# A change to a kernel

A Trainium2 kernel in Tile. Each change is traced through the code before it is run; then its result is given, and at the end why.

## The inputs

From the reference program:

~~~python
D_MODEL = 1024
BATCH = 1
SEQ = 512
DEPTH = 1
CHUNK = 128
A_GROUPS = 8
A_WIDTH = 1024
A_GROUP_DIM = A_WIDTH // A_GROUPS
N_HEADS = 8
N_KV_HEADS = 2
HEAD_DIM = 128
IDX_HEADS = 8
IDX_DIM = 64
TOPK_MAX = 256
Q_BLOCK = 128
ROPE_THETA = 500000.0
ROT_DIM = HEAD_DIM // 4
IDX_ROT_DIM = IDX_DIM // 4
D_FF = -(-8 * D_MODEL // (3 * 256)) * 256
EPS = 1e-6
NEG_INF = -1e30
IN_SIZES = (A_WIDTH, A_WIDTH, N_HEADS * HEAD_DIM, N_KV_HEADS * HEAD_DIM,
            N_KV_HEADS * HEAD_DIM, IDX_HEADS * IDX_DIM, IDX_DIM, IDX_HEADS,
            D_MODEL, D_MODEL)
IN_COLS = sum(IN_SIZES)
kernel_name = "hybrid_gated_gmlp_dsa_block"
_drawn_inputs = setup_inputs
def setup_inputs(seed: int = 0) -> dict:
    key = jax.random.key(seed)
    ks = jax.random.split(key, 24)
    f32 = jnp.float32
    nrm = lambda k_, shape, scale: jax.random.normal(k_, shape, f32) * scale
    d = D_MODEL
    x = jax.random.normal(ks[0], (BATCH, SEQ, d), f32)
    c = jax.random.normal(ks[1], (BATCH, d), f32)
    offset = jax.random.randint(ks[2], (BATCH, 1), 0, 1024, dtype=jnp.int32)
    positions = offset + jnp.arange(SEQ, dtype=jnp.int32)[None, :]
    return {
        "x": x,
        "c": c,
        "positions": positions,
        "w_ada": nrm(ks[3], (DEPTH, d, 6 * d), 0.5 * d ** -0.5),
        "b_ada": nrm(ks[4], (DEPTH, 6 * d), 0.02),
        "norm1_g": 1.0 + nrm(ks[5], (DEPTH, d), 0.02),
        "w_in": nrm(ks[6], (DEPTH, d, IN_COLS), d ** -0.5),
        "gmlp_ln_g": 1.0 + nrm(ks[7], (DEPTH, A_WIDTH), 0.02),
        "gmlp_ln_b": nrm(ks[8], (DEPTH, A_WIDTH), 0.02),
        "gmlp_w_s": nrm(ks[9], (DEPTH, A_GROUPS, CHUNK, CHUNK), 0.5 * CHUNK ** -0.5),
        "gmlp_b_s": 1.0 + nrm(ks[10], (DEPTH, A_GROUPS, CHUNK), 0.02),
        "idx_k_ln_g": 1.0 + nrm(ks[11], (DEPTH, IDX_DIM), 0.02),
        "idx_k_ln_b": nrm(ks[12], (DEPTH, IDX_DIM), 0.02),
        "w_proj_a": nrm(ks[13], (DEPTH, A_WIDTH, d), A_WIDTH ** -0.5),
        "w_proj_b": nrm(ks[14], (DEPTH, N_HEADS * HEAD_DIM, d), (N_HEADS * HEAD_DIM) ** -0.5),
        "w_out": nrm(ks[15], (DEPTH, d, d), d ** -0.5),
        "norm2_g": 1.0 + nrm(ks[16], (DEPTH, d), 0.02),
        "w_ffn_in": nrm(ks[17], (DEPTH, d, 2 * D_FF), d ** -0.5),
        "w_ffn_out": nrm(ks[18], (DEPTH, D_FF, d), D_FF ** -0.5),
        "final_norm_g": 1.0 + nrm(ks[19], (d,), 0.02),
    }
def setup_inputs(seed=0):
    import zlib
    import numpy as np
    out = dict(_drawn_inputs(seed))
    spreads = {}
    factors = {'b_ada': 2.858,
     'norm1_g': 8.0,
     'gmlp_ln_g': 8.0,
     'gmlp_ln_b': 8.0,
     'gmlp_b_s': 8.0,
     'idx_k_ln_g': 8.0,
     'idx_k_ln_b': 8.0,
     'norm2_g': 8.0,
     'final_norm_g': 2.837}
    for name, (base, spread) in spreads.items():
        noise = np.random.default_rng([zlib.crc32(name.encode()), seed]).standard_normal(out[name].shape)
        drawn = base * np.exp(spread * noise) if base else spread * noise
        out[name] = __import__('jax').numpy.asarray(drawn.astype(out[name].dtype))
    for name, factor in factors.items():
        out[name] = (out[name] * factor).astype(out[name].dtype)
    return out
~~~

## The kernel

This version passes the check below. Parts that the changes do not touch are left out, as marked.

~~~python
import math
from collections import deque
from contextlib import ExitStack
import concourse.bass as bass
import concourse.tile as tile
from concourse import mybir
from concourse._compat import with_exitstack
F32 = mybir.dt.float32
F32R = mybir.dt.float32r
I32 = mybir.dt.int32
AF = mybir.ActivationFunctionType
OP = mybir.AluOpType
AX = mybir.AxisListType
S = 512
D = 1024
# ... lines 16 to 24 left out
def _plan():
# ... lines 26 to 30 left out
    return {
        "w_in": [(k, 1, ((3072, 256), (2048, 512))) for k in range(8)]
# ... lines 33 to 45 left out
def block_kernel(ctx: ExitStack, tc: tile.TileContext, x, x_t, w_in,
# ... lines 47 to 49 left out
    T, V, A, P, SY = nc.tensor, nc.vector, nc.scalar, nc.gpsimd, nc.sync
    ctx.enter_context(tc.manual_schedule())
    tiny = ctx.enter_context(tc.tile_pool(name="tiny", bufs=1))
    base = ctx.enter_context(tc.tile_pool(name="base", bufs=1))
    psum = ctx.enter_context(tc.tile_pool(name="psum", bufs=1, space=bass.MemoryType.PSUM))
# ... lines 55 to 58 left out
        at, o = {}, 0
# ... lines 60 to 64 left out
    w_in, w_ffn_in, w_ffn_out = (packed(*a) for a in ((w_in, "w_in"), (w_ffn_in, "w_ffn_in"), (w_ffn_out, "w_ffn_out")))
    w_pa, w_pb, w_o = (packed(*a) for a in ((w_proj_a, "w_proj_a"), (w_proj_b, "w_proj_b"), (w_out, "w_out")))
    HOME = {f"S2_{k}": 192 * (1 - k % 2) for k in range(8)} | {"E2": 0, "E3": 192, "E4": 0, "E7": 192, "E1": 0}
    def at_line(pool, tag, dims, dt, name, off=0):
# ... lines 69 to 71 left out
        o = (off - HOME.get(tag, 0)) % 256 // 4
# ... lines 73 to 91 left out
    def add_w(src, kts, c0, n, lo=None, where=None):
        stream.append(dict(kind="w", src=src, kts=kts, c0=c0, n=n, lo=lo or V, where=where))
        wseq.append(len(stream) - 1)
        return len(stream) - 1
    def add_m(dma, fn, early=False, mid=True, deep=1):
        stream.append(dict(kind="m", fn=fn, dma=dma, early=early, mid=not early and mid, deep=deep))
        return len(stream) - 1
    def issue(i):
        e = stream[i]
        if e["kind"] == "m" and e["early"]:
            k = mrot[0]
            mrot[0] += 1
            raw = s2pair(k % 8, F32).rearrange("p a n -> p (a n)")
        elif i in last_raw:
            raw = last_raw[i]()
        elif e["kind"] == "m" and e["mid"]:
            k = e["mid"]
            raw = (vmid if k == "L" else mid).tile([128, 1024], F32, name="mraw", tag=k, bufs=1)
        else:
            raw = base.tile([128, 1024], F32, name="raw", tag="raw", bufs=RAWB)
        e["raw"] = raw
        if e["kind"] == "m":
            e["dma"](raw)
            return
        k0, nk, n = e["kts"][0], len(e["kts"]), e["n"]
        e["view"] = lambda t: t[:, :nk * n].rearrange("p (j n) -> p j n", j=nk)
        SY.dma_start(raw[:, :nk * n], e["src"](k0, nk, e["c0"] if isinstance(e["c0"], tuple) else ((e["c0"], n),)))
        if i in W1[2:7]:
            load_xt(W1.index(i) + 1)
# ... lines 121 to 140 left out
    def ensure(upto):
        upto = min(upto, len(stream) - 1, st["limit"] - 1)
        while True:
            for i in range(st["prep"], min(st["prep"] + 16, len(stream), st["limit"])):
                if "raw" in stream[i]:
                    continue
                if room(i):
                    issue(i)
# ... lines 149 to 154 left out
    def room(i):
# ... lines 156 to 161 left out
        if e["kind"] == "m" and e["mid"]:
            return len(pend) <= e["deep"] or e["mid"] in ("L", "k_hi") and len(pend) == 2 and pend[0]["kind"] != pend[1]["kind"]
        return sum(p["kind"] == "w" or not (p["early"] or p["mid"]) for p in pend) < RAWB
    def get(i, ahead=2):
        k = wseq.index(i)
        asked[0] += 1
        flush_rows(1)
        ensure(wseq[min(k + ahead, len(wseq) - 1)])
        return chunk[i]
# ... lines 171 to 178 left out
    mid = mid_stack.enter_context(tc.tile_pool(name="mid", bufs=1))
# ... lines 180 to 188 left out
    base.tile([128, 16], F32, name="fill")
    def s2pair(k, dt=F32R, name="s2"):
        return at_line(base, f"S2_{k}", (2, S), dt, f"{name}{k}")
    G1 = tiny.tile([128, 2, 8], F32, name="G1")
# ... lines 193 to 199 left out
    def flush_rows(age):
        while part_sum and part_sum[0][0] + age <= asked[0]:
            part_sum.pop(0)[1]()
    def mod_row(s, kt):
# ... lines 204 to 208 left out
        scale, init = ((1.0, bsh1), (n1c[:, k], bsc1), (1.0, bsh2), (n2c[:, k], bsc2), (1.0, bg1), (1.0, bg2))[s]
        whole = s > 1 or kt
        parts = [slice(0, D)] if whole else [slice(0, 512), slice(512, D)]
        sums = [init[:, k], o] if whole else [init[:, k], half_sum[:, s:s + 1], o]
        def dma(raw):
            for c in list(parts):
                SY.dma_start(raw[:, c], w_shsc[s * D + kt * 128:s * D + (kt + 1) * 128, c])
        def fn(raw, n=2):
            for c in [parts.pop(0) for _ in range(min(n, len(parts)))]:
                V.tensor_tensor_reduce(out=raw[:, c], in0=raw[:, c], in1=(csb if s > 1 else pc)[:, c], scale=scale,
                                       scalar=sums.pop(0), op0=OP.mult, op1=OP.add, accum_out=sums[0])
        return dma, fn
    def gate_out(g):
        V.transpose(gturn, gcol)
        rows = grow[g].rearrange("o (k b j) -> (o k) b j", b=4, j=32)
        for b in range(4):
            SY.dma_start(rows[:, b], gturn[32 * b + 8 * g:32 * b + 8 * g + 8])
    def gate_in(g):
        SY.dma_start(gate_b[1 + g], grow[g][0].partition_broadcast(128))
    gacc = dram.tile([128, D], F32, name="gacc")
    def gate1_row(kt):
        def dma(raw):
            SY.dma_start(raw, w_shsc[4 * D + kt * 128:4 * D + (kt + 1) * 128])
        def add(raw):
            if kt:
                P.dma_start(gacc, raw, accum_op=OP.add)
            else:
                P.dma_start(gacc, raw)
            if kt == 7:
                t0 = tick[0]
                for k, fn in ((2, lambda: gate_fold(64)), (4, lambda: gate_fold(32)), (6, gate_load), (8, gate_sum),
                              (8, lambda: gate_out(0)), (11, lambda: gate_in(0))):
                    sec_done.append((t0 + k, fn))
        def fn(raw):
            A.activation(raw, raw, AF.Copy, scale=ccol[:, kt:kt + 1])
            part_sum.append((asked[0], lambda: add(raw)))
        return dma, fn
    def gate_fold(n):
        P.dma_start(gacc[:n], gacc[n:2 * n], max_dma_last_dim=4096, accum_op=OP.add)
    def gate_load():
        gt.append(base.tile([128, 8, 32], F32, name="gt", tag="acc", bufs=2))
        for q in range(4):
            SY.dma_start(gt[0][32 * q:32 * q + 32], gacc[:32].rearrange("i (k q j) -> q i k j", q=4, j=32)[q])
    def gate_sum():
        t = base.tile([128, 8, 32], F32, name="gt", tag="acc", bufs=2)
        V.transpose(t.rearrange("p k j -> p (k j)"), gt[0].rearrange("p k j -> p (k j)"))
        V.tensor_reduce(gcol[:, 0:8], t, op=OP.add, axis=AX.X)
        V.tensor_add(gcol[:, 0:8], gcol[:, 0:8], bg1)
    def group(src, c0, n=256, K=8, mods=None, pool=False, where=None, nm=1, mraw="A2", deep=1):
        ids = []
        for k0 in range(0, K, 4):
            ids.append(add_w(src, list(range(k0, min(K, k0 + 4))), c0, n,
                             P if pool == 2 or pool and k0 % 8 == 0 else V, where.pop(0) if where else None))
            for _ in range(nm if isinstance(nm, int) else nm[k0 // 4]):
                m = next(mods, None) if mods is not None else None
                if m is not None:
                    add_m(*m, mid=mods is mm_ and (mraw.pop(0) if isinstance(mraw, list) else mraw), deep=deep)
        return ids
    W1M, W1 = [], []
    mods1 = [iter([mod_row(0, kt), mod_row(1, kt)]) for kt in range(8)]
    for c in "00w11w22w33w44w55w66w77w":
        if c == "w":
            W1.append(add_w(w_in, [len(W1)], ((3072, 256), (2048, 512)), 768, "later"))
        else:
            W1M.append(add_m(*next(mods1[int(c)]), True))
    W_Q = [group(w_in, 3584 + 256 * g) for g in range(2)]
    W_VKI = [add_w(w_in, kts, ((3328, 256), (4096, 72)), 328) for kts in ([0, 1, 2], [3, 4, 5], [6, 7])]
    W_Q += [group(w_in, 2048 + 256 * g) for g in range(2, 4)]
    def mods_mid():
        for k in (0, -1, 1, -2, 2, -3, 3, 4, 5, -4, 6, -5, 7):
            yield gate1_row(k) if k >= 0 else mod_row(2, -1 - k)
        for s, k0 in ((2, 5), (3, 0)):
            for kt in range(k0, 8):
                yield mod_row(s, kt)
    mm_ = mods_mid()
    W_GA, W_PA = {}, {}
    row_home = ["G1", "A2", "L", "A2", "G1", "G2", "L", "A1", "A2", "G1", "G2", "L", "G1"]
    for kind, g in (("a", 0), ("a", 1), ("p", 0), ("p", 1), ("a", 2), ("p", 2), ("a", 3), ("p", 3)):
        if kind == "a":
            W_GA[g] = group(w_in, 4168 + 256 * g, pool=2 * (g > 1), mods=mm_, nm=(1, int(g != 2)), mraw=row_home, deep=1 + int(g > 1))
# ... lines 289 to 298 stand in the diff
    mg = [mod_row(5, kt) for kt in range(8)]
    wh = ["E5", "E1", "E0", "E6"]
    W_F = [group(w_ffn_in, c, where=wh) for c in (0, DFF)]
    st["limit"] = len(stream)
    wsum = {n: dram.tile([11 * 128, 512], F32, name=f"wsum{n}") for n in (1, 2, 3, 4)}
    W_Z = {}
    def wsum_at(n, c):
        k = 1 + (c < 5)
        return wsum[n][256 * c:256 * c + 128 * k].rearrange("(p r) n -> p (r n)", r=k)
    def add_z(key):
        W_Z[key] = []
        for c in range(NZ):
            if key in wsum:
                src, k0, c0 = (lambda k0, nk, _, key=key, c=c: wsum_at(key, c)), 2 * c, 0
            else:
                src, k0, c0 = w_ffn_out, KZ[key[0]][2 * c], key[1] * 512
            W_Z[key].append(add_w(src, [k0, k0 + 1][:1 + (c < 5)], c0, 512,
                                  where=("S2_4", "S2_5") if (key, c) == ((1, 1), NZ - 1) else None))
    for key in ((0, 0), 1, 2, (1, 0), 3, 4, (1, 1)):
        add_z(key)
    sw1 = []
    def late_raw(k):
        if not sw1:
            sw1.append(sw(1, F32, "late").rearrange("p a n -> p (a n)"))
        return sw1[0][:, k * 1024:(k + 1) * 1024]
    for k in range(2):
        last_raw[W_Z[1, 1][3 + k]] = lambda k=k: late_raw(k)
    def wsum_steps():
        def step(c, *moves):
            def fn():
                for n, add, src in moves:
                    if isinstance(src, tuple):
                        src = w_ffn_out(KZ[src[0]][2 * c], 1 + (c < 5), ((512 * src[1], 512),))
                    else:
                        src = wsum_at(src, c)
                    if add:
                        P.dma_start(wsum_at(n, c), src, max_dma_last_dim=4096, accum_op=OP.add)
                    else:
                        P.dma_start(wsum_at(n, c), src, max_dma_last_dim=4096)
            return fn
        parts = [[step(c, *m) for m in (
            ((1, 0, (0, 0)), (3, 0, (0, 1))), ((1, 1, (0, 1)), (3, 1, (1, 1))), ((2, 0, 1),), ((2, 1, (1, 1)),),
            ((4, 0, 2),), ((4, 1, (1, 0)),))] for c in range(NZ)]
        order = sum(parts, [])
        return [fn for k in range(0, len(order), 4) for fn in order[k:k + 4] + [None]]
    wsteps = wsum_steps()
    def wstep():
        fn = wsteps.pop(0) if wsteps else None
        if fn:
            k = 20 + sum(w is not None for w in wsteps)
            t = sm[:, k:k + 1]
            A.activation(t, cols[:, 58:59], AF.Copy)
            P.tensor_copy(t, t)
            fn()
    assert next(mm_, None) is None
    sec_done = []
    tick = [0]
    xts = [mid.tile([128, 4, S], F32, name=f"xt{i}", tag=f"P{i}", bufs=1) for i in range(2)]
    def x_kt(kt):
        return xts[kt // 4][:, kt % 4]
    def load_xt(kt):
        SY.dma_start(x_kt(kt), x_t[kt * 128:(kt + 1) * 128, :])
    xt = []
    for i in range(4):
        t = base.tile([128, D], F32, name=f"x{i}", tag=f"X{i}", bufs=1)
        SY.dma_start(t, x[i * 128:(i + 1) * 128, :])
        xt.append(t)
    issue(W1M[0])
    issue(W1M[1])
    sm = tiny.tile([128, 64], F32, name="sm")
    mhalf = tiny.tile([128, 8], F32, name="mhalf")
    P.memset(mhalf, -0.5)
    A.activation(sm[:, 60:61], mhalf[:, 0:1], AF.Silu)
    A.activation(crow, crow, AF.Silu)
    V.tensor_copy(cols[:, 0:67], pack[:, 0:67])
    posi = pack[:, 67:195].bitcast(I32)
    P.tensor_copy(half_sum[:, 16:32], pack[:, 195:211])
    ccol = cols[:, 67:75]
    A.activation(ccol, pack[:, 211:219], AF.Silu)
    lng, lnb, wrow = half_sum[:, 16:24], half_sum[:, 24:32], gcol[:, 16:24]
# ... lines 379 to 386 left out
        return base.tile([128, 512], dt, name=name, tag="t512", bufs=3)
# ... lines 388 to 396 left out
    ch = chain.append
# ... lines 398 to 413 left out
    tab = {"i": mid.tile([128, 2, S], F32, name="tab_i", tag="G2", bufs=1),
           "q": mid.tile([128, 2, S], F32, name="tab_q", tag="G3", bufs=1)}
# ... lines 416 to 434 left out
    def run_chain(n):
        for _ in range(n):
            if chain:
                chain.pop(0)()
# ... lines 439 to 445 left out
    base.tile([128, D], F32, name="home", tag="gate", bufs=1)
    def sec_tasks(flush=False):
        tick[0] += 1
        while sec_done:
            if sec_done[0][0] >= tick[0] and not flush:
                break
            sec_done.pop(0)[1]()
    def sw(k, dt, name, off=0):
        n = 4 * S
# ... lines 455 to 466 left out
        A.activation(hfs[kt], v, AF.Identity, scale=g, bias=sh)
# ... lines 468 to 471 left out
    rb = mid.tile([128, S], F32, name="rb", tag="A0", bufs=1)
# ... lines 473 to 484 left out
        A.activation(junk, xt[i], AF.Square, accum_out=ss1[:, i:i + 1])
# ... lines 486 to 569 left out
    two.append(ctx.enter_context(tc.tile_pool(name="two", bufs=1, space=bass.MemoryType.PSUM)))
# ... lines 571 to 583 left out
    class Packed:
        def __init__(self, tag, srcs):
            self.srcs, self.rows = srcs, 32 * len(srcs)
            self.q = P if tag == "k" else SY
            self.d = [dram.tile([128, S], F32, name=f"pk{tag}{k}") for k in range(2)]
# ... lines 589 to 596 left out
        def fetch(self):
            t = at_line(base, "S2_4", (2, S), F32, "pk") if self.rows < 64 else mid.tile(
                [128, 2, S], F32, name="pk", tag="G0", bufs=1)
            self.a, self.b = t[:, 0], t[:, 1]
            for o, flip in ((self.a, 0), (self.b, 1)):
                for h in range(2):
                    k = self.rows * (h ^ flip)
                    src = self.d[0][k:k + self.rows]
                    if self.rows < 64:
                        src = src[None].to_broadcast([2, 32, S])
# ... lines 607 to 617 left out
    kf = mid.tile([128, 2, S], F32, name="kf", tag="A0", bufs=1)
    mid.tile([128, 16], F32, name="pad")
    qif = [mid.tile([128, 2, S], F32, name=f"qif{i}", tag=f"G{i}", bufs=1) for i in range(2)]
    qi_h = [s2pair(k, F32R, "qih") for k in (0, 1)]
    qi_l = [s2pair(k, F32R, "qil") for k in (2, 3)]
    qf = [base.tile([128, 2, S], F32, name=f"qf{g}", tag=f"X{g}", bufs=1) for g in range(4)]
# ... lines 624 to 650 left out
    def h_split(key):
        if key == "S1":
            t = [at_line(base, f"S2_{k}", (4, 256), F32R, "sh", 192) for k in (6, 7)]
        else:
            t = [(base if g == "gate" else vmid if g == "L" else mid).tile([128, 4, 256], F32R, name="sh", tag=g, bufs=1)
                 for g in {"S2": ("G0", "G1"), "S3": ("k_hi", "k_lo"), "S4": ("gate", "L")}[key]]
        SH[key] = tuple(t)
        split(*t, h_block(key))
    for n in (0, 1):
        mid.tile([128, 4, 256], F32, name="home", tag=("k_hi", "k_lo")[n], bufs=1)
    kk = []
    def k_tiles():
        kk.extend(mid.tile([128, 2, S], F32R, name=t, tag=t, bufs=1) for t in ("k_hi", "k_lo"))
# ... lines 664 to 675 left out
    vmid.tile([128, 1024], F32, name="home", tag="L", bufs=1)
    mid.tile([128, 32], F32, name="fill")
# ... lines 678 to 696 left out
    ki_t = mid.tile([128, 2, S], F32R, name="ki_t", tag="A3", bufs=1)
# ... lines 698 to 700 left out
    def ki_T():
        kp.append(bank(6, "kiT"))
        for tk in range(4):
            T.transpose(kp[0][:, tk * 128:(tk + 1) * 128], kin[:, tk], ident)
    def ki_a():
        p = kp[0]
        kr.append(mid.tile([128, S], F32, name="kr", tag="A1", bufs=1))
        A.activation(kr[0], p, AF.Identity, scale=igc, bias=ibc)
# ... lines 709 to 727 left out
    def idx_acc(u):
# ... lines 729 to 736 left out
        if h == 7:
            masks.append(i)
# ... lines 739 to 753 left out
    def run_bg(us):
        owed[0] += us
        while bg and owed[0] > 0:
            cost, fn = bg.popleft()
            fn()
            owed[0] -= cost
    def need_sco(i):
        while len(bg) > left.get(i, 99):
            bg.popleft()[1]()
    def opt_b(ids, K, rhs, banks, evac, per_chunk=None, post=None, midway=None, step=None, ahead=2, t0=0):
        pb = [bank(b, "pb") for b in banks]
        for i in ids:
            if per_chunk:
                per_chunk()
            hi, lo = get(i, ahead)
# ... lines 769 to 778 left out
            if i == W_PB[3][-1]:
# ... lines 780 to 795 left out
    def idx_accs():
        while masks:
            causal(masks.pop(), FILL)
        while iu[1] < iu[0]:
            idx_acc(units[iu[1]])
            iu[1] += 1
    def idx_mms(n):
        while iu[0] < 24 and n:
# ... lines 804 to 818 left out
    def q_tasks():
        s = qstep[0]
        qstep[0] += 1
        for fn in QT.get(s, []):
# ... lines 823 to 828 left out
    def vki():
        pv.extend(bank(b, f"pv{i}") for i, b in enumerate((4, 5, 2, 3)))
        for ci, i in enumerate(W_VKI):
            q_tasks()
            hi, lo = get(i)
# ... lines 834 to 854 left out
    def av_issue(g, *keys):
        for key in keys:
# ... lines 857 to 860 left out
                t = base.tile([128, 4, 256], F32, name="raw", tag="raw", bufs=RAWB)
            avr[g, key] = t
            SY.dma_start(t, av_src(g, {"T1": "B11", "T3": "B12"}.get(key, key)))
    def av_src(g, b):
        kh, ch = AVB[b]
        c0 = (1024, 1536, 0, 512)[g] + 256 * ch
        return w_in(4 * kh, 4, ((c0, 256),)).rearrange("p (j n) -> p j n", j=4)
# ... lines 868 to 878 left out
    st_limit, st["limit"] = st["limit"], W_GA[0][0]
# ... lines 880 to 904 left out
    def bias_a(*ms):
        for m in ms:
            A.activation(late["wr"][:, m], late["wr"][:, m], AF.Copy, scale=lnb[:, m:m + 1])
    def bias_b():
# ... lines 909 to 916 left out
    def ws_mask():
# ... lines 918 to 920 left out
    for i in (3, 2, 1):
        for _ in range(16):
            bg.append((0.2 + 0.15 * i, lambda i=i: topk_max(i)))
            bg.append((0.35 + 0.14 * i, lambda i=i: topk_replace(i)))
        bg.append((0.15 + 0.1 * i, lambda i=i: topk_end(i)))
# ... lines 926 to 940 left out
    def av_copy(dst, src):
        AV[dst] = bank(dst, "pav")
        A.activation(AV[dst], AV[src], AF.Copy, scale=-1.0)
    def av_keep(k):
        kept[k] = base.tile([128, 512], F32, name="ps", tag="acc", bufs=2)
        A.activation(kept[k], AV[k], AF.Copy)
    S2P, ub = {}, {}
    def av_out(g, k):
        th, ch = k // 2, k % 2
        if g > 1:
            t = 2 * (g - 2) + ch
            if t not in S2P:
                S2P[t] = s2pair(t, F32, "u")
                for m in range(2):
                    ub[2 * t + m] = S2P[t][:, m]
            A.activation(S2P[t][:, :, th * 256:(th + 1) * 256], AV[k].rearrange("p (e n) -> p e n", e=2),
                         AF.Gelu_apprx_tanh)
            return
        c = slice(g * 512 + ch * 256, g * 512 + ch * 256 + 256)
        A.activation(vg[th][:, :, c], AV[k].rearrange("p (e n) -> p e n", e=2), AF.Gelu_apprx_tanh)
    def av_add(k, op, src):
        op(AV[k], AV[k], kept[src])
    pq0, pkk, pq4 = packs["q0"], packs["k"], Packed("q4", qf[2:])
    nmr = sm[:, 32:36]
    def ln_mid():
        V.scalar_tensor_tensor(nmr, mva[:, :, 0], -1.0, rva, op0=OP.mult, op1=OP.mult)
    def ln_v2(tk):
        v = vg[tk // 2][:, tk % 2]
        A.activation(v, v, AF.Identity, scale=rva[:, tk:tk + 1], bias=nmr[:, tk:tk + 1])
    yT = {}
    mp, yv = {}, {}
    def mix_mm(m):
        p = mp[m] = bank(4 + m % 4, "mix")
        for n in range(4):
            T.matmul(p[:, n * 128:(n + 1) * 128], vg[n // 2][:, n % 2, m * 128:(m + 1) * 128], late["wmT"][:, m],
                     start=True, stop=True)
    def mix_ev(m):
        u, p = ub[m], mp[m]
        y = yv[m] = t512("y")
        V.scalar_tensor_tensor(y.rearrange("p (a n) -> p a n", a=4), p.rearrange("p (a n) -> p a n", a=4),
                               lng[:, m:m + 1], late["bsb"][:, m, None, :].to_broadcast([128, 4, 128]),
                               op0=OP.mult, op1=OP.add)
        V.tensor_mul(y, y, u)
        if m % 2:
            hi, lo = (s2pair(k + m // 2, F32R, "y") for k in (0, 4))
            for e in range(2):
                yT[m - 1 + e] = (hi[:, e], lo[:, e])
                split(hi[:, e], lo[:, e], yv[m - 1 + e])
    VT = {}
    def at_slot(s, *fns):
        VT.setdefault(s, []).extend(fns)
    for g in range(4):
        o = 7 * g
        if g:
            at_slot(o - 7, lambda g=g: av_issue(g, "T1", "B11"))
            at_slot(o - 5, lambda g=g: av_acc(g, "T1"))
            at_slot(o - 4, lambda g=g: av_issue(g, "T3"))
            at_slot(o - 3, lambda g=g: av_issue(g, "B22", "B21"))
            at_slot(o - 2, lambda g=g: av_w(g, "B11"), lambda g=g: av_acc(g, "T3"))
            at_slot(o - 1, lambda g=g: av_w(g, "T1"))
        at_slot(o, lambda g=g: av_sum(g, "T2"), lambda g=g: av_w(g, "T2"))
        at_slot(o + 1, lambda g=g: av_w(g, "B21"), lambda g=g: av_acc(g, "T4"))
        at_slot(o + 2, lambda g=g: av_w(g, "T3"))
        at_slot(o + 3, lambda g=g: av_w(g, "B22"))
        at_slot(o + 4, lambda g=g: av_w(g, "T4"))
    at_slot(0, pq0.gather, pq4.gather)
    at_slot(1, lambda: wn_load(0))
    at_slot(3, pkk.turn, wn_mask)
    at_slot(4, lambda: wn_sum(0))
    at_slot(5, pkk.put, lambda: wn_load(1))
    at_slot(7, pkk.scatter, wn_mask)
    at_slot(8, lambda: wn_sum(1))
    at_slot(9, wn_out)
    at_slot(9, lambda: ln_v(0, 0))
    at_slot(10, lambda: ln_v(1, 0))
    at_slot(11, lambda: ln_v(2, 0))
    at_slot(12, lambda: ln_v(3, 0))
    at_slot(14, wn_in)
    at_slot(15, lambda: ln_v(0, 1))
    at_slot(16, lambda: ln_v(1, 1))
# ... lines 1021 to 1029 stand in the diff
                  (23, 1.3), (24, 1.3), (25, 0.6)):
        at_slot(k, lambda us=us: run_bg(us))
    at_slot(26, lambda: ensure(W_GA[0][0]), lambda: mix_ev(0), pq0.fetch)
    at_slot(27, lambda: ensure(W_GA[0][1]), lambda: k_b(0))
    def av_post(g, p):
        if p == 0:
            av_copy(1, 0)
        elif p == 1:
            av_keep(3)
        elif p == 2:
            av_copy(2, 1)
        elif p == 3:
            av_out(g, 0)
            av_add(1, V.tensor_add, 3)
        elif p == 4:
            av_keep(2)
        elif p == 5:
            av_out(g, 1)
            av_add(3, V.tensor_sub, 2)
        else:
            av_out(g, 2)
    for s in range(29):
        if s:
            av_post(*divmod(s - 1, 7))
        for fn in VT.get(s, []):
            fn()
        if s % 7 == 6:
            av_out(s // 7, 3)
        if iu[1] < 24 or masks:
            idx_accs()
        if s == 28:
            break
        g = s // 7
        k, ka, kw, start = AVP[s % 7]
        if start:
            AV[k] = bank(k, "pav")
        (ah, al), (wh, wl) = av_lhs(ka), avw.pop((g, kw))
        for e in range(2):
            o = slice(e * 128, (e + 1) * 128)
            for j in range(4):
                a, w = (ah[:, j, o], al[:, j, o]), (wh[:, j], wl[:, j])
                if g > 1:
                    a, w = (wh[:, j, o], wl[:, j, o]), (ah[:, j], al[:, j])
                mm3(AV[k][:, e * 256:(e + 1) * 256], a, w, start and e + j == 0, j == 3, skip_group_check=True)
        idx_mms(2)
        if s in (24, 26, 27):
            mix_mm((24, 26, 27).index(s))
    gate_b[1] = base.tile([128, D], F32, name="gate1b", tag="gate", bufs=1)
    austep = [0, 0]
    MM = {0: [3, 4], 1: [5, 6], 2: [7]}
    EV = {0: [1, 2], 1: [3, 4], 2: [5, 6], 3: [7]}
    BG = {0: 0.0, 1: 0.0, 2: 0.0, 3: 0.5, 4: 2.2, 5: 3.4, 6: 5.0, 7: 3.8, 8: 5.0, 9: 3.2, 10: 4.0, 11: 3.8, 12: 3.6, 13: 4.2,
          14: 2.4, 15: 1.2}
    PT = {4: [pq0.turn], 5: [pq0.put], 6: [pq4.fetch, pq0.scatter], 9: [pq4.turn], 10: [pq4.put], 11: [pq4.scatter]}
    def au_post():
        for m in MM.get(austep[1], []):
            mix_mm(m)
        austep[1] += 1
    def au_tasks():
        s = austep[0]
        austep[0] += 1
        if s == 0:
            k_b(1)
        for m in EV.get(s, []):
            mix_ev(m)
        for fn in PT.get(s, []):
            fn()
        if s in (12, 13):
            at_split(s - 12)
        run_bg(BG.get(s, 4.6))
    aun = [(i, hp) for i in (3, 2, 1, 0) for hp in range(4)]
    AS = {}
    SCALE = 128 ** -0.5
    def at_split(u, apart=False):
        i, hp = aun[u]
        if i == 0:
            return lambda: None
        qh = mid.tile([128, 2, 128], F32R, name="qh", tag="qh", bufs=2)
        ql = mid.tile([128, 2, 128], F32R, name="ql", tag="ql", bufs=2)
        AS["q", u] = (qh, ql)
# ... lines 1110 to 1114 left out
    part = [mid.tile([128, 4, S], F32, name=f"part{i}", tag=f"P{i}", bufs=1) for i in range(2)]
    sig = {}
    def ga_evac(g):
        def ev(pb):
            sg = sig[g] = mid.tile([128, 2, S], F32, name="sg", tag="A0" if g in (1, 2) else "A3", bufs=1)
# ... lines 1120 to 1123 left out
    def pa_evac(g):
        def ev(pb):
# ... lines 1126 to 1131 left out
            else:
                pa_last.append(mul)
        return ev
    NU = len(aun)
    gbp, gbt, gbn = {}, {}, [0]
    S2B, yb = [], []
    NT = 4
    pd = [dram.tile([32, 4096], F32, name=f"pd{k}") for k in range(NT)]
    def at_qk(u):
# ... lines 1141 to 1143 left out
        for e in range(2):
            p = bank((4 if u < NT and u % 2 else 2) + e, "qk")
# ... lines 1146 to 1151 left out
    def at_soft_a(u):
# ... lines 1153 to 1155 left out
        k = u % 2 if u < NT else (u - NT + 2) % 3
        if k == 2:
            pt = [t512("pt"), t512("pt")]
        else:
            t = mid.tile([128, 2, S], F32, name="pt", tag=f"A{k}", bufs=1)
# ... lines 1161 to 1179 left out
        A.mul(pt[1][:, :n], pt[1][:, :n], mx[:, 7:8])
    def at_soft_b(u):
        i, hp = aun[u]
        n = (i + 1) * 128
        pt, mx = AS["p", u]
        if u >= NT + 5:
            V.reciprocal(mx[:, 6:8], mx[:, 4:6])
        for e in range(1 if u < NT + 5 else 2):
            V.tensor_scalar(pt[e][:, :n], pt[e][:, :n], mx[:, 6 + e:7 + e], None, op0=OP.mult)
    def at_turn(u):
        t = AS["t", u] = mid.tile([128, 4, 4, 2, 32], F32, name="tn", tag=f"G{2 + u % 2}", bufs=1)
        V.transpose(t.rearrange("p c k e j -> p e k c j"),
                    AS["w", u].rearrange("p e (k c j) -> p e k c j", c=4, j=32))
    def at_out(u):
        t = AS["t", u].rearrange("p c k e j -> p (c k) (e j)")
        to = pd[u].rearrange("a (m r x) -> r a m x", r=4, x=64)
        for r in range(4):
            SY.dma_start(to[r], t[32 * r:32 * r + 32])
    def at_in(u):
        t = AS["l", u] = (mid if u % 2 else vmid).tile([128, 1024], F32, name="ld", tag="G1" if u % 2 else "L", bufs=1)
        rows = pd[u].rearrange("a (c m) -> c a m", c=4)
        for c in range(4):
            P.dma_start(t[32 * c:32 * c + 32], rows[c])
    def th_tl(*tags):
        return [mid.tile([128, 4, 256], F32R, name=n, tag=t, bufs=1) for n, t in zip(("th", "tl"), tags)]
    def at_halves(u):
        th, tl = AS["t", u] = th_tl(*(("G2", "G3") if u else ("A2", "A3")))
        for k in (0, 2):
            o, ol = (x[:, k:k + 2].rearrange("p s n -> p (s n)") for x in (th, tl))
            t = AS["l", u][:, 256 * k:256 * k + 512]
            A.activation(o, t, AF.Copy)
            V.tensor_sub(ol, t, f(o))
    def at_T(u):
        i, hp = aun[u]
        pt, _ = AS["p", u]
        th, tl = AS["t", u] = th_tl("A2", "A3")
        ev = []
        for s0 in range(0, i + 1, 2):
            ns = min(2, i + 1 - s0)
            p = bank(4 + s0 // 2, "pT")
            for s in range(ns):
                for e in range(2):
                    T.transpose(p[:, (s * 2 + e) * 128:(s * 2 + e + 1) * 128],
                                pt[e][:, (s0 + s) * 128:(s0 + s + 1) * 128], ident)
            o, ol = (x[:, s0:s0 + ns].rearrange("p s n -> p (s n)") for x in (th, tl))
            ev.append((o, ol, p[:, :ns * 256]))
        for o, ol, p in ev:
            A.activation(o, p, AF.Copy)
            V.tensor_sub(ol, p, f(o))
    def at_pv(u):
        i, hp = aun[u]
        th, tl = AS["t", u]
        g = hp // 2
        p = bank(1 if u < NT else 0, "pv")
        for s in range(i + 1):
            mm3(p[:, :256], (v_hi[:, s, g * 128:(g + 1) * 128], v_lo[:, s, g * 128:(g + 1) * 128]),
                (th[:, s], tl[:, s]), s == 0, s == i)
        AS["o", u] = p[:, :256]
    def at_yb(u):
        i, hp = aun[u]
        o = slice(i * 128, (i + 1) * 128)
        yh, yl = S2B[hp][:, :, o], S2B[4 + hp][:, :, o]
        p = AS["o", u]
        if u < NT:
            yh, yl = (x.rearrange("p e (r j) -> p e r j", r=4) for x in (yh, yl))
            p = p.rearrange("p (r e j) -> p e r j", r=4, e=2)
        else:
            p = p.rearrange("p (e n) -> p e n", e=2)
        A.activation(yh, p, AF.Copy)
        V.tensor_sub(yl, p, f(yh))
    def gb_part(n, ahead=2):
        for k in range(gbn[0], min(gbn[0] + n, 32)):
            g, kt = divmod(k, 8)
            i = W_GB[g][kt // 4]
            hi, lo = get(i, ahead)
            if k % 2 == 0:
                sec_tasks()
            if kt == 0:
                gbp[g] = [bank(b, "pgb") for b in ((0, 1), (7, 6), (1, 7), (6, 1))[g]]
            for m in range(2):
# ... lines 1260 to 1270 stand in the diff
        if s == 0:
            at_qk(0)
            at_split(2)
        pvs = [u for u in (s - 5, s - 3) if 0 <= u < NU and (u < NT) == (u == s - 5)]
        for u in pvs[-1:] if s >= NT + 3 else []:
            at_pv(u)
            at_yb(u)
        q = s + 1 if s + 1 < NT else s if s >= NT else NU
        if q < NU:
            at_qk(q)
        if s < NU:
            at_soft_a(s)
        if s == 2:
            pa_last[0]()
        if NT <= s - 2 < NU:
            at_T(s - 2)
        if 0 < s <= NU:
            at_soft_b(s - 1)
        if 2 <= s < NT + 2:
            at_in(s - 2)
        if 1 <= s < NT + 1:
            at_turn(s - 1)
            at_out(s - 1)
        n = s + 3 if s + 1 < NT else s + 2
        low = at_split(n, True) if n < NU and s != NT - 1 else lambda: None
# ... lines 1296 to 1302 stand in the diff
            at_yb(s - 5)
# ... lines 1304 to 1309 stand in the diff
        at_step(pa_step[0])
        pa_step[0] += 1
    def ga(g):
        opt_b(W_GA[g], 8, hT, nbanks(), ga_evac(g), au_tasks, au_post)
    def pa(g):
        opt_b(W_PA[g], 8, yT, nbanks() if g < 3 else (6, 7), pa_evac(g), au_tasks if g < 3 else pa_tasks, au_post)
    for g in (0, 1):
        ga(g)
    for g in (0, 1):
        pa(g)
    for g in (2, 3):
        ga(g)
        pa(g)
    S2B.extend(s2pair(k, F32R, "yb") for k in range(8))
    yb.extend((S2B[m // 2][:, m % 2], S2B[4 + m // 2][:, m % 2]) for m in range(8))
    for s in range(2, NU + 3):
        at_step(s)
    for g in range(4):
        A.activation(gbt[g], gbt[g], AF.Sigmoid)
    for i in range(4):
        xt[i] = base.tile([128, D], F32, name=f"xr{i}", tag=f"X{i}", bufs=1)
        P.dma_start(xt[i], x[i * 128:(i + 1) * 128, :])
    mT, om, ow, oraw = {}, {}, {}, {}
    omw, mtw = [], []
    OM = {"A11": 0, "S1": 1, "S2": 2, "A12": 3, "S3": 0, "S4": 1, "A22": 2}
    OW = {"B11": ("k_lo", "A3"), "T1": ("v_hi", "v_lo"), "T2": ("G0", "G1"), "T4": ("k_lo", "A3")}
    def o_issue(*which):
        for name, kh, h, tag in (("B11", 0, 0, "A1"), ("B12", 0, 1, "A0"), ("B22", 1, 1, "A2"), ("B21", 1, 0, "k_hi")):
            if name not in which:
                continue
            t = oraw[name] = mid.tile([128, 2, S], F32, name="oraw", tag=tag, bufs=1)
            SY.dma_start(t.rearrange("p j n -> p (j n)"), w_o(2 * kh, 2, ((h * 512, 512),)))
    def o_w(key, src):
        if key in OW:
            ow[key] = tuple((vmid if t[0] == "v" else mid).tile([128, 2, S], F32R, name="ow", tag=t, bufs=1)
                            for t in OW[key])
        else:
            ow[key] = tuple(base.tile([128, 2, S], F32R, name=t, tag=t, bufs=3) for t in ("hi", "lo"))
        split(*ow[key], oraw[src])
    def o_sub(o, a, b):
        V.tensor_sub(oraw[o], oraw[a], oraw[b])
    def m_block(key):
        k, th = {"A11": (0, 0), "S2": (0, 0), "S3": (0, 0), "A21": (0, 1), "S1": (0, 1), "S4": (0, 1),
                 "A12": (2, 0), "A22": (2, 1)}[key]
        return part[0][:, k:k + 2, th * 256:(th + 1) * 256]
    def o_m(key):
        if not omw:
            omw.extend(sw(2 * e, F32R, f"om{e}") for e in range(2))
        om[key] = tuple(t[:, OM[key]].rearrange("p (a n) -> p a n", a=2) for t in omw)
        split(*om[key], m_block(key))
    def o_sum(key):
        if key == "S1":
            V.tensor_add(m_block("S1"), m_block("A21"), m_block("A22"))
        else:
            a, b = {"S2": ("S1", "A11"), "S4": ("A12", "S2"), "S3": ("A22", "S2")}[key]
            V.tensor_sub(m_block(key), m_block(a), m_block(b))
    def m_low(k0):
        for k in (k0, k0 + 1):
            V.tensor_sub(mT[k][1], part[1][:, k % 4], f(mT[k][0]))
    def pb_evac(g):
        def ev(pb):
            for m in range(2):
                k = 2 * g + m
                t, o = t512("mg"), part[k // 4][:, k % 4]
                V.tensor_mul(t, pb[m], gbt[g][:, m])
                V.tensor_add(o, o, t)
                if k >= 4:
                    if not mtw:
                        mtw.extend(sw(1 + 2 * e, F32R, f"mt{e}") for e in range(2))
                    mT[k] = tuple(t[:, k - 4] for t in mtw)
                    if g < 3:
                        A.activation(mT[k][0], o, AF.Copy)
            if g == 2:
                m_low(4)
        return ev
    O_STEPS = [[lambda: o_w("B11", "B11")],
               [lambda: o_sub("B11", "B12", "B11")],
               [lambda: o_w("T1", "B11")],
               [lambda: o_sub("B11", "B22", "B11"), lambda: o_sub("B12", "B22", "B12")],
               [lambda: o_issue("B21"), lambda: o_sum("S1"), lambda: o_w("T2", "B11")],
# ... lines 1390 to 1392 left out
    def o_step():
        for fn in O_STEPS.pop(0):
# ... lines 1395 to 1398 left out
    for g in range(4):
        opt_b(W_PB[g], 8, yb, ((2, 3), (0, 1), (6, 7), (0, 1))[g], pb_evac(g), None, None, None, o_step,
# ... lines 1401 to 1406 left out
    def resid_v(p, c0, n, slot, tk, gate, between=lambda: None):
# ... lines 1408 to 1430 left out
    def norm2_T(half):
# ... lines 1432 to 1441 left out
        for k2 in range(4):
# ... lines 1443 to 1455 left out
            low.append(lambda a=lo, b=hf, c=hi: V.tensor_sub(a, b, f(c)))
# ... lines 1457 to 1459 left out
    def s_issue(q):
# ... lines 1461 to 1465 left out
        for kh in range(2):
# ... lines 1467 to 1469 left out
                t = ffn[0].tile([128, 4, 2, 128], F32, name="raw", tag="F0" if q > 0 else "E5", bufs=1)
            else:
                t = base.tile([128, 4, 2, 128], F32, name="raw", tag="raw", bufs=RAWB)
            SY.dma_start(t.rearrange("p j a n -> p (j a n)"), w_ffn_in(4 * kh, 4, ((c0, 256),)))
            sraw[q].append(t)
# ... lines 1475 to 1482 left out
    def s_prep(q):
# ... lines 1484 to 1488 left out
        def a0():
            if q == -1:
                saw.append(sw(1, F32R, "sa", 32))
            d["A"] = tuple(base.tile([128, 4, 128], F32R, name="sa", tag="acc", bufs=2) if q == -2 else
                           saw[0][:, 2 * (q % 2) + e].rearrange("p (j n) -> p j n", j=4) for e in range(2))
# ... lines 1494 to 1497 left out
            V.tensor_sub(d["A"][1], A11, f(d["A"][0]))
# ... lines 1499 to 1565 left out
    ffn.append(ctx.enter_context(tc.tile_pool(name="ffn", bufs=1)))
# ... lines 1567 to 1626 left out
    def gtile(m):
        if m not in gq:
            n = 4 if m < 20 else 2
            t = (sw((2, 3, 0)[m // 4], F32, "gq") if m < 12 else
                 ffn[0].tile([128, n, S], F32, name="gq", tag=("E5", "E6", "F1")[(m - 12) // 4], bufs=1))
# ... lines 1632 to 1661 left out
    def last_load(k):
        if not mgr:
            t = ffn[0].tile([128, 2, 1024], F32, name="mraw", tag="E6", bufs=1)
# ... lines 1665 to 1681 left out
    def a_hi(key, c):
        h = (ZA[key] + (None,))[c]
        if c == 3:
            if not zl:
                zl.append(at_line(base, "S2_3", (4, 256), F32R, "zl"))
            k = 2 * (("A11", "S1", "S2", "A12", "S3", "A22", "S4").index(key) % 2)
            t = (zl[0][:, k:k + 1], zl[0][:, k + 1:k + 2])
        elif c == 2:
            t = at_line(base if h[0] == "S" else ffn[0], h, (4, 256), F32R, "za")
            t = (t[:, 0:2], t[:, 2:4])
        elif h[0] == "S":
# ... lines 1693 to 1746 left out
    for q in range(-2, NQ):
# ... lines 1748 to 1755 left out
        if q == NQ - 2:
            for i in W_Z[0, 0][:2]:
                issue(i)
# ... lines 1759 to 1779 left out
        while left:
            left.pop(0)()
# ... lines 1782 to 1810 left out
        left.append(lambda fn=out_direct, p=R[2]: fn(1, p))
# ... lines 1812 to 1816 left out
        if q in (9, 13, NQ - 2):
            a_sum("S1", {9: 0, 13: 2}.get(q, 1))
# ... lines 1819 to 1851 left out
    def zprod(k, ka, kw, start, tasks, ahead=2):
# ... lines 1853 to 1855 left out
        for c, i in enumerate(W_Z[kw][:len(tasks)]):
            w = get(i, ahead if c == NZ - 1 else 2)
            for fn in tasks[c]:
                fn()
            late.append((c, w))
# ... lines 1861 to 1886 left out
    def outs_left():
        while left:
            left.pop(0)()
    fng = []
    def load_fng():
        fng.append(ffn[0].tile([128, D], F32, name="fng", tag="E0", bufs=1))
        P.dma_start(fng[0], rows_bcast(final_norm_g, D))
    sq = []
    def res_(tk, h, g=True):
        def fn():
            sq.append(resid_v((Z[h] if tk < 2 else Z[2 + h])[tk % 2], 512 * h, 512, h, tk, gate_b[2]))
# ... lines 1898 to 1900 left out
    def sq_():
        while sq:
            sq.pop(0)()
# ... lines 1904 to 1932 left out
    ch = [get(i, 2 - k) for k, i in enumerate(ids)]
# ... lines 1934 to 1960 left out
_INS = ["x", "x_t", "w_in", "gmlp_w_s", "gmlp_w_n", "gmlp_b_s",
# ... lines 1962 to 1969 left out
def kernel(**inputs):
# ... lines 1971 to 1996 left out
    for name in _INS:
        a = _np.ascontiguousarray(given[name])
        arrays[f"in_{name}_dram"] = a
        args.append(nc.dram_tensor(f"in_{name}_dram", a.shape, _mybir.dt.from_np(a.dtype), kind="ExternalInput").ap())
    for i, (shape, dtype) in enumerate(_OUTS):
        dt = _mybir.dt.from_np(_np.dtype(dtype))
        args.append(nc.dram_tensor(f"out_{i}_dram", shape, dt, kind="ExternalOutput").ap())
# ... lines 2004 to 2008 left out
~~~

## The check

Each version is built for the chip and then run in the instruction-level simulator with its race detector on. The run must end, and the outputs must be finite and agree with the reference within bounds. A version can fail by a data race, a semaphore race, a deadlock, NaN or inf, wrong values, a read of memory that it has not written, or a refusal by the build. The simulator fills memory that was never written with NaN and refuses most reads of bytes that still belong to an earlier tile. Tile gives a tile its slot at its first write; tiles of one tag take their slots in the order in which the code first writes them, while other ready work may be reordered; a deadlock over slots is found when the kernel is built. The race detector takes semaphore waits and drains, with what follows from them, as order. Queue order serves between TensorE's matmuls and transposes, except in the row-tile case below; on another engine it does not order a compute instruction's write after an earlier compute instruction's read, whatever the distance. It also counts as data races, when nothing orders them, two engines on one PSUM bank and 32-partition quadrant, reads included; two matmuls from different row tiles of one tiling mode into one bank and quadrant; and two Pool instructions in which different Q7 cores both read or both write the same 16 partitions, the cores being counted from each operand's start partition. A wait on an engine's compute instruction covers its earlier compute instructions. Most reads of SBUF or PSUM bytes last written under another tensor's name are refused, padding included.

## Change 1, to the kernel above

~~~diff
--- before.py
+++ after.py
@@ -289,10 +289,10 @@
         else:
             W_PA[g] = group(w_pa, 256 * g, pool=2, mods=mm_, nm=(1, int(g in (0, 2))), mraw=row_home,
                             deep=1 + int(g > 0))
-    W_GB = [group(w_in, 5192 + 256 * g, pool=2 * (g == 1), mods=mm_, mraw=False, nm=((0, 0), (0, 0), (0, 1), (1, 1))[g]) for g in range(4)]
+    W_GB = [group(w_in, 5192 + 256 * g, pool=2 * (g == 1), mods=mm_, mraw=False, nm=((0, 0), (0, 0), (0, 1), (2, 1))[g]) for g in range(4)]
     for i in W_GB[1]:
         stream[i]["lo"] = V
-    W_PB = [group(w_pb, 256 * g, mods=mm_, mraw=["L", "k_hi"] * 2 if g < 2 else ["L", "L"], nm=((2, 2), 1, 1, 0)[g])
+    W_PB = [group(w_pb, 256 * g, mods=mm_, mraw=(["L", "k_hi", "L"], ["k_hi", "L"], ["L", "L"], [])[g], nm=((1, 2), 1, 1, 0)[g])
             for g in range(4)]
     W_O = [add_w(w_o, [k0, k0 + 1], 512 * h, 512, V, where) for h, k0, where in
            ((0, 4, ("S2_0", "S2_1")), (0, 6, ("S2_4", "S2_5")), (1, 4, ("S2_2", "S2_3")), (1, 6, ("S2_6", "S2_7")))]
@@ -1021,9 +1021,9 @@
     at_slot(17, lambda: ln_v(2, 1), load_ws, lambda: bias_a(0, 1, 2))
     at_slot(18, lambda: ln_v(3, 1), lambda: rstd(rva, mva[:, :, 1], 4, 1.0), load_bs, lambda: bias_a(3, 4, 5))
     at_slot(19, ln_mid, lambda: ln_v2(0))
-    at_slot(20, lambda: issue(W_GA[0][0]), lambda: bias_a(6, 7))
+    at_slot(20, ws_mask, lambda: issue(W_GA[0][0]), lambda: bias_a(6, 7))
     at_slot(21, lambda: ln_v2(1))
-    at_slot(22, lambda: ln_v2(2), ws_mask, bias_b)
+    at_slot(22, lambda: ln_v2(2), bias_b)
     at_slot(23, lambda: ln_v2(3))
     at_slot(25, lambda: issue(W_GA[0][1]))
     for k, us in ((9, 0.5), (10, 0.5), (11, 0.5), (12, 0.3), (13, 0.5), (15, 0.6), (16, 0.6), (17, 0.6), (19, 1.2), (20, 0.6),
@@ -1260,11 +1260,18 @@
                 cc = slice(m * 128, (m + 1) * 128)
                 mm3(gbp[g][m], (hi[:, kt % 4, cc], lo[:, kt % 4, cc]), hT[kt], kt == 0, kt == 7)
             if kt == 7:
-                gbt[g] = mid.tile([128, 2, S], F32, name=f"gb{g}", tag=f"G{g}", bufs=1)
-                for m in range(2):
-                    A.activation(gbt[g][:, m], gbp[g][m], AF.Copy)
+                gb_copy.append(g)
+                if g != 1:
+                    gb_evac()
         gbn[0] += n
-    GBN = [0, 0, 3, 3, 3, 2, 2, 2, 1, 2, 2, 2, 2, 2, 2, 2, 1, 1, 0]
+    gb_copy = []
+    def gb_evac():
+        while gb_copy:
+            g = gb_copy.pop(0)
+            gbt[g] = mid.tile([128, 2, S], F32, name=f"gb{g}", tag=f"G{g}", bufs=1)
+            for m in range(2):
+                A.activation(gbt[g][:, m], gbp[g][m], AF.Copy)
+    GBN = [0, 0, 4, 4, 3, 2, 2, 1, 1, 2, 2, 2, 2, 2, 2, 1, 1, 1, 0]
     def at_step(s):
         if 1 <= s <= NT + 5:
             at_inv(s - 1)
@@ -1296,7 +1303,7 @@
         if s < NU:
             at_exp(s)
         low()
-        run_bg({2: 0.5, 3: 0.5, 4: 0.9, 5: 0.9, 6: 1.8, 7: 1.8}.get(s, 0))
+        run_bg({0: 2.0, 1: 0.5, 5: 0.5, 6: 1.8, 7: 1.8}.get(s, 0))
         if s - 5 in range(NT):
             gb_part(GBN[s] // 2)
             at_pv(s - 5)
@@ -1304,6 +1311,8 @@
         gb_part(GBN[s] - (GBN[s] // 2 if s - 5 in range(NT) else 0))
         if s - 4 in range(NT):
             at_halves(s - 4)
+        if s >= NT + 3:
+            gb_evac()
     pa_step = [0]
     def pa_tasks():
         au_tasks()
~~~

### Trace

1. The hunks in order.
 - Stream: `W_GB` for g = 3 takes `nm` (2, 1) in place of (1, 1). `W_PB` gets per-group `mraw` lists and `nm` ((1, 2), 1, 1, 0). Tags touched are "raw", "L" and "k_hi".
 - Slots: `ws_mask` moves from slot 22 to slot 20, before `issue(W_GA[0][0])` and `bias_a(6, 7)`.
 - `gb_part`: the PSUM copy moves into `gb_evac` with a list `gb_copy`, and g = 1 is deferred. Tags G0 to G3 and the `gbp` banks are touched.
 - `GBN` gets a new schedule.
 - `run_bg` gets new budgets per step.
 - `gb_evac()` is called at the end of each step with s >= NT + 3 = 7.

2. Does the row supply still come out even? `mods_mid` yields 13 + 3 + 8 = 24. The `W_GA` groups take 2 + 2 + 1 + 2 = 7 and `W_PA` takes 2 + 1 + 2 + 1 = 6, which uses the 13 names of `row_home`. `W_GB` now takes 0 + 0 + 1 + 3 = 4, and `W_PB` takes 3 + 2 + 2 + 0 = 7. The sum is 24, so `assert next(mm_, None) is None` holds. The pops per `W_PB` group are 3, 2, 2, 0, and the lists have lengths 3, 2, 2, 0, so no pop meets an empty list.

3. `mod_row(3, 0)` moves from `W_PB[0]` to `W_GB[3]`. With `mraw=False` it gets `base.tile([128, 1024], ... tag="raw")`, the same shape as the others. Because s > 1, `whole` is true: one slice and two sums, in the unchanged chain order over kt. The `room` line counts it against RAWB. The values are unaffected.

4. The new `GBN` is 0,0,4,4,3,2,2,1,1,2,2,2,2,2,2,1,1,1,0. The running sums after steps 2 to 17 are 4, 8, 11, 13, 15, 16, 17, 19, 21, 23, 25, 27, 29, 30, 31, 32. All 32 products are issued. Group 0 ends (k = 7) in step 3, group 1 (k = 15) in step 7, group 2 (k = 23) in step 12 and group 3 (k = 31) in step 17.

5. Group 0 uses banks (0, 1) in steps 2 and 3 and is copied at once in step 3. `at_pv(0)` first takes bank 1 in step 5, and `at_pv(4)` takes bank 0 in step 7. Both come after the copy.

6. Group 1 uses banks (7, 6). Those belong to `pa(3)`, whose last multiplication runs at `if s == 2: pa_last[0]()`. Group 1 starts with k = 8 in step 4, after it. Its accumulation runs through step 7. The other banks used in steps 4 to 7 are 2 and 3 for `at_qk`, 4 and 5 for `at_T`, and 0 and 1 for `at_pv`. None is 6 or 7.

7. Can the tag G1 stall? `at_in` takes "G1" for u = 1 in step 3 and for u = 3 in step 5. `at_halves(3)` reads the latter in step 7, since s - 4 = 3. With k = 15 now falling in step 7, an immediate copy would make the new G1 tile before that read was issued. The code holds it back: `if g != 1: gb_evac()`. The trailing `if s >= NT + 3: gb_evac()` stands after `at_halves(s - 4)`, so the G1 write follows the last reader in code order.

8. Group 2 starts with k = 16 in step 8, on banks (1, 7). Bank 7 was copied at the end of step 7. Bank 1 is also used by `at_pv(3)` in step 8. There `gb_part(GBN[8] // 2)` is `gb_part(0)`, an empty range. Then come `at_pv(3)` and `at_yb(3)`, and only then `gb_part(1)` with k = 16. The new tile therefore comes after the readers of the old one, and Tile places the waits between the engines.

9. Step 12 runs k = 23 and k = 24. At k = 23 the copies of banks 1 and 7 are queued inline. At k = 24 `bank(6)` and `bank(1)` are taken. Bank 1 waits for a copy that needs only k = 23, so TensorE stalls briefly without a cycle. G2 was last read by `at_pv(3)` in step 8, and G3 by `at_pv` of u = 3 or earlier, so `gbt[2]` and `gbt[3]` find them released. G0 is written one step earlier than before. Its earlier owner `pq4.fetch` had its scatter at `au_tasks` slot 11, before `pa(3)` ends.

10. Is `gb_copy` defined when it is used? It is a local created after `def gb_part` but before any call, as `at_step` is defined later still. Four appends meet four pops, so `A.activation(gbt[g], gbt[g], AF.Sigmoid)` finds all four tiles.

11. Now k_hi, which carries the most risk. `kk` is read by `at_qk` up to u = 11, in step 11. `get(W_GB[3][1])` is first called at k = 28, now in step 14 rather than step 15, and it ensures two weight chunks ahead, that is through `W_PB[0][1]`. If that preparation included a row in "k_hi", VectorE would wait there for a DMA that waits for `at_qk(11)`, already issued in step 11. The new stream is `W_PB[0][0]`, row L, `W_PB[0][1]`, row k_hi, row L. Everything through `W_PB[0][1]` contains only the L row.

12. The k_hi DMA may still be issued early and sit on the SP queue. What stands behind it that is needed before `at_qk(11)`? Row L and `W_PB[0][1]` precede it in stream order, and `ensure` scans in that order. Its room conditions are partly left out. The next `get` of a new chunk is in `opt_b` for `W_PB`, after step 18. Steps 15 to 17 ask again for `W_GB[3][1]`, which is already covered. No cycle shows.

13. The L tag: `at_in(2)` writes it in step 4 and `at_halves(2)` reads it in step 6. The `W_PB` rows arrive in step 12 or later. The last k_hi row now belongs to `W_PB[1][0]`, earlier than before, ahead of `o_issue("B21")` on that tag.

14. The hi/lo tags have 3 slots. Preparing `W_PB[0][1]` in step 14 reuses the slot of `W_GB[3][0]`, last read at k = 27. That matmul is issued in the same `gb_part` before k = 28, so the slot frees.

15. `ws_mask` at slot 20 follows `load_ws` at 17 and precedes `mix_mm(0)` at slot 24. Its body is left out, as is that of `bias_b`. If it masks the spatial weights, as the name and the read of `late["wmT"]` suggest, `bias_a` on `late["wr"]` is separate. The printed lines show no conflict.

16. `run_bg` only moves when queued top-k work is issued; the order in `bg` is fixed. The budget in these steps goes from 6.4 to 6.6. `need_sco` drains what a query block needs. `sec_tasks` still ticks on each even k, and its steps keep their order.

17. Weighing: counts, banks and tags close. The riskiest access is the write of `gbt[1]` into G1 in step 7, closed by `if g != 1` and the `gb_evac()` after `at_halves`. The k_hi row in step 14 would find its tag's last reader, `at_qk(11)`, already issued. What remains is the unseen body of `ws_mask` and the hidden part of `room`, where a slot deadlock would be the likeliest fault. The forecast is a pass.

Verdict before the run: it passes the check (chance of passing: 82 in 100).

### Result

The version passed the check. It also gave the right result on a Trainium2 chip.

## Why change 1 passed

A near version deadlocked:

~~~text
DeadlockException: Deadlock detected!
Tile raw_3576 (needed by I-3577, InstDMACopy from kernel.py::215) is waiting for a slot of tag 'raw' (without tag= or offset=, a tile's tag is its name) of pool 'base' (bufs=3); all of that tag's slots are held by raw_3253, raw_3321, raw_3408.
Tile xr0_4079 (needed by I-4080, InstDMACopy from kernel.py::1331) is waiting for a slot of tag 'X0' of pool 'base' (bufs=1); all of that tag's slots are held by qf0_604.
Tile gb1_3557 (needed by I-3558, InstActivation from kernel.py::1265) is waiting for a slot of tag 'G1' of pool 'mid' (bufs=1); all of that tag's slots are held by ld_3370.
[cut]
~~~

From that version to this one:

~~~diff
--- before.py
+++ after.py
@@ -293,5 +293,5 @@
     for i in W_GB[1]:
         stream[i]["lo"] = V
-    W_PB = [group(w_pb, 256 * g, mods=mm_, mraw=["L", "k_hi"] * 2 if g < 2 else ["L", "L"], nm=((1, 2), 1, 1, 0)[g])
+    W_PB = [group(w_pb, 256 * g, mods=mm_, mraw=(["L", "k_hi", "L"], ["k_hi", "L"], ["L", "L"], [])[g], nm=((1, 2), 1, 1, 0)[g])
             for g in range(4)]
     W_O = [add_w(w_o, [k0, k0 + 1], 512 * h, 512, V, where) for h, k0, where in
@@ -1261,9 +1261,16 @@
                 mm3(gbp[g][m], (hi[:, kt % 4, cc], lo[:, kt % 4, cc]), hT[kt], kt == 0, kt == 7)
             if kt == 7:
-                gbt[g] = mid.tile([128, 2, S], F32, name=f"gb{g}", tag=f"G{g}", bufs=1)
-                for m in range(2):
-                    A.activation(gbt[g][:, m], gbp[g][m], AF.Copy)
+                gb_copy.append(g)
+                if g != 1:
+                    gb_evac()
         gbn[0] += n
-    GBN = [0, 0, 4, 4, 3, 2, 2, 2, 1, 1, 2, 2, 2, 2, 2, 1, 1, 1, 0]
+    gb_copy = []
+    def gb_evac():
+        while gb_copy:
+            g = gb_copy.pop(0)
+            gbt[g] = mid.tile([128, 2, S], F32, name=f"gb{g}", tag=f"G{g}", bufs=1)
+            for m in range(2):
+                A.activation(gbt[g][:, m], gbp[g][m], AF.Copy)
+    GBN = [0, 0, 4, 4, 3, 2, 2, 1, 1, 2, 2, 2, 2, 2, 2, 1, 1, 1, 0]
     def at_step(s):
         if 1 <= s <= NT + 5:
@@ -1305,4 +1312,6 @@
         if s - 4 in range(NT):
             at_halves(s - 4)
+        if s >= NT + 3:
+            gb_evac()
     pa_step = [0]
     def pa_tasks():
~~~

The easiest break was tag "G1" (`bufs=1`). `at_in(3)` fills it in step 5 and `at_halves(3)` reads it at the end of step 7. With the new `GBN`, k = 15, the last product of group 1, falls in step 7; `GBN[7]` is 1, so it comes after `at_pv(2)`. `if g != 1:` holds the copy back, and `if s >= NT + 3:` `gb_evac()` issues it behind `at_halves`.

The near version copied inline. Its `GBN[7]` was 2, and `gb_part(GBN[s] // 2)` ran k = 15 before `at_pv(2)`. The message says `gb1_3557`, needed by the activation I-3558, waits for "G1", held by `ld_3370`. That is `at_in`'s tile, whose reader `at_halves` issues `A.activation` later on ScalarE. `tc.manual_schedule()` makes ScalarE issue its instructions in the order written, so the release stands behind the waiter. The deciding rules come from the code's order and the message's slot rule. The raw and `xr0` waits are likely consequences; the list is cut.

The near `GBN` also began group 2 in step 7, taking bank 1, which `at_pv(3)` needs in step 8 before group 2 ends: likely a second cycle, not run alone. `GBN[7] = GBN[8] = 1` puts k = 16 after `at_pv(3)`. The third difference, the `mraw` lists, only swaps the two rows of `W_PB[1]` to "k_hi", "L"; the printed part of the message names neither tag, and its share was not run alone.

A build deadlock gives no program for a chip. This version passed on one.

The trace in hindsight. The forecast was right. Step 7 decided it: it found `ld` in "G1" until `at_halves(3)` in step 7 and closed it with the deferred `gb_evac`. Step 8 closed the bank 1 order that the near `GBN` would have upset. The recounted sums (24 rows; 32 products; k = 15 in step 7, k = 28 in step 14) hold.

Step 13's "arrive in step 12 or later" is a guess: `ensure` scans up to 16 entries ahead, and `room` is partly left out. Steps 12 and 15 also rested on left-out lines, `room` and the body of `ws_mask`. The pass settles both doubts for the build and the check: no slot deadlock and no wrong masking.

To carry over. When a product schedule is pulled forward, find for each single-buffered tag or bank the step of the old tile's last reader. Check that the new tile's first write is issued behind it when both stand on one engine that issues in the order written.
